# Two-layer transformer: gated FFN, Fourier mixing, neighbourhood and latent attention

A Trainium2 kernel in Tile, and a series of changes to it. Each change is traced through the code, then its result is given.

The residual stays in SBUF as eight tiles `xk`, and the operands of `mm3` are split into a high and a low `F32R` part, so that it builds one product from three TensorE matmuls. In `ffn`, each `Mat` forms one 256 by `2 * nh` tile of the gate or up projection with seven Strassen-style products over the blocks that `wnorm` prepares. `ready` applies `Silu`, multiplies gate by up and writes one half of an activation pair into the four-buffer pool `ap`. The generators `dsteps` and `steps` are advanced from the end of `product`, so the down projection and the modulation vectors are woven between the products. Tile derives the waits between engines from the order in which the code reads and writes each tile, and a tile's slot returns after its last recorded access.

## The inputs

The reference program's inputs, by name, type and shape:

~~~text
x: float32 [1, 512, 1024]
c: float32 [1, 1024]
ctx: float32 [1, 256, 1024]
c_ctx: float32 [1024]
ada_w: float32 [2, 1024, 9216]
ada_b: float32 [2, 9216]
norm_g: float32 [2, 3, 1024]
ffn_w_gate: float32 [2, 2, 1024, 2816]
ffn_w_up: float32 [2, 2, 1024, 2816]
ffn_w_down: float32 [2, 2, 2816, 1024]
ab_w_in: float32 [1, 1024, 2048]
ab_rpb: float32 [1, 8, 15, 31]
ab_w_out: float32 [1, 1024, 1024]
mla_w_in: float32 [1, 1024, 576]
mla_g_q: float32 [1, 384]
mla_g_kv: float32 [1, 128]
mla_w_uq: float32 [1, 384, 1536]
mla_w_uk: float32 [1, 128, 1024]
mla_w_uv: float32 [1, 128, 1024]
mla_w_o: float32 [1, 1024, 1024]
final_g: float32 [1024]
~~~

## The kernel

This version passes the check below. Parts that the changes do not touch are left out, as marked.

~~~python
from contextlib import ExitStack, contextmanager
import numpy as np
import concourse.bass as bass
import concourse.tile as tile
from concourse import mybir
from concourse.masks import make_identity
F32 = mybir.dt.float32
F32R = mybir.dt.float32r
AF = mybir.ActivationFunctionType
ALU = mybir.AluOpType
AX = mybir.AxisListType
P = 128
D = 1024
KD = D // P
SEQ = 512
CTX = 256
T = SEQ + CTX
FF = 2816
NF = FF // P
EPS = 1e-6
NEG = -1e30
LAT = (0, SEQ, 0)
CTXG = (SEQ, CTX, 1)
BOTH = (LAT, CTXG)
HALVES = ((0, 256, 0), (256, 256, 0))
NH = 260
NC = 130
def _program(tc, A, stages=None):
    nc = tc.nc
    es = ExitStack()
    PS = bass.MemoryType.PSUM
    def pool(name, bufs, stack=es, **kw):
        return stack.enter_context(tc.tile_pool(name=name, bufs=bufs, **kw))
# ... lines 34 to 40 left out
    def psum_scope(**tags):
        with ExitStack() as st:
            old = dict(psum)
            for tag, bufs in tags.items():
                psum[tag] = pool("ps_" + tag, bufs, st, space=PS)
            yield
            psum.clear()
            psum.update(old)
    def bgt():
        return psum["bg"].tile([P, 1024], F32, name="bg")
    def smt(tag="sm"):
        return psum[tag].tile([P, 512], F32, name=tag)
    ident = const.tile([P, P], F32, name="ident")
    make_identity(nc, ident)
    ones = const.tile([P, P], F32, name="ones")
    nc.vector.memset(ones, 1.0)
    eps = const.tile([P, 1], F32, name="eps")
    nc.vector.memset(eps, EPS)
    def cload(name, shape):
        t = const.tile(shape, F32, name="c_" + name)
        nc.scalar.dma_start(t, A[name])
        return t
# ... lines 63 to 68 left out
    sc = const.tile([P, KD, 2], F32, name="sc")
    nc.scalar.activation(sc, cond, AF.Silu)
    def make_sel(p):
        sel = p.tile([P, KD, 4, 32], F32R, name="sel")
        nc.vector.memset(sel.bitcast(F32), 0.0)
        for q in range(4):
            nc.scalar.copy(sel[:, :, q, 0:2], sc)
            nc.vector.tensor_tensor(sel[:, :, q, 2:4], sc, sel[:, :, q, 0:2].bitcast(F32), op=ALU.subtract)
        return sel
    onesel = const.tile([P, 2, 4, 32], F32R, name="onesel")
# ... lines 79 to 82 left out
    for k in range(KD):
        xk.append(const.tile([P, T], F32, name=f"x{k}"))
    def xload(k, g):
        sl = slice(g[0], g[0] + g[1])
        nc.sync.dma_start(xk[k][:, sl], A["xT"][k][:, sl])
    mod = [[const.tile([P, KD, 2], F32, name=f"mod{l}_{m}") for m in range(9)] for l in range(2)]
    amul = [[const.tile([P, KD, 2], F32, name=f"am{l}_{j}") for j in range(3)] for l in range(2)]
    def split(hi, lo, src, eng=None):
        nc.scalar.copy(hi, src)
        (eng or nc.vector).tensor_tensor(lo, src, hi.bitcast(F32), op=ALU.subtract)
    def wsplit(src, cols=512):
        hi = wp.tile([P, 512], F32R, name="whi")
        lo = wp.tile([P, 512], F32R, name="wlo")
        split(hi[:, :cols], lo[:, :cols], src)
        return hi, lo
    def wraw(src, ring=None):
        w = (ring or w32p).tile([P, 512], F32, name="w32")
        w = w[:, :src.shape[-1]]
        nc.sync.dma_start(w, src)
        return w
    def wload(src, ring=None):
        cols = src.shape[-1]
        out = []
        for c in range(0, cols, 512):
            n = min(512, cols - c)
            out.append(wsplit(wraw(src[:, c:c + n], ring), n))
        return out
    def wcols(w, c0, n=P):
        t, o = divmod(c0, 512)
        return [z[:, o:o + n] for z in w[t]]
    def mod_done(l, m):
        j, kind = divmod(m, 3)
        if kind == 1:
            nc.vector.scalar_tensor_tensor(amul[l][j], mod[l][m], 1.0, ng[:, 3 * l + j],
                                           op0=ALU.add, op1=ALU.mult)
        if kind == 2 and j != 1:
            nc.vector.tensor_scalar(mod[l][m], mod[l][m], 0.5, None, op0=ALU.mult)
    def mod_spread(l, m, ps, ncol, tpool, half=None):
        cols = 1024 if half is None else 512
        k0 = 4 * (half or 0)
        ks = slice(k0, k0 + cols // P)
        t = tpool.tile([P, cols], F32, name="gt", bufs=1)
        nc.vector.transpose(t, ps)
        tv = t.rearrange("p (n q j) -> p n q j", q=4, j=32)
        for q in range(4):
            r = slice(32 * q, 32 * q + 32)
            o = mod[l][m][r, ks]
            nc.vector.tensor_tensor(o, tv[r, :, q, 0:2], adab[r, l, m * KD + ks.start:m * KD + ks.stop, :],
                                    op=ALU.add)
            if ncol == 4:
                nc.vector.tensor_tensor(o, o, tv[r, :, q, 2:4], op=ALU.add)
        if half != 0:
            mod_done(l, m)
    def gemv_first(sel, tpool, ring):
        for m in (1, 0):
            ps = bgt()
            for k in range(KD):
                w = wload(A["ada_w"][0, k * P:(k + 1) * P, m * D:(m + 1) * D], ring=ring)
                xload(k, LAT if m == 1 else CTXG)
                st_ = sel[:, k].rearrange("p a b -> p (a b)")
                for half in range(2):
                    c = slice(half * 512, (half + 1) * 512)
                    nc.tensor.matmul(ps[:, c], st_, w[half][0], start=(k == 0), stop=False)
                    nc.tensor.matmul(ps[:, c], st_, w[half][1], start=False, stop=(k == KD - 1))
            mod_spread(0, m, ps, 4, tpool)
    def graw(src, p):
        w = p.tile([P, 512], F32, name="gw", bufs=2)
        nc.sync.dma_start(w, src)
        return w
    def gemv(l, m, acc_pool):
        for half in range(2):
            cols = slice(m * D + half * 512, m * D + (half + 1) * 512)
            acc = [acc_pool.tile([P, 512], F32, name=f"gacc{v}", bufs=1) for v in range(2)]
            for k in range(KD):
                w = graw(A["ada_w"][l, k * P:(k + 1) * P, cols], acc_pool)
                for v in range(2):
                    if k == 0:
                        nc.vector.tensor_scalar(acc[v], w, sc[:, k, v:v + 1], None, op0=ALU.mult)
                    else:
                        nc.vector.scalar_tensor_tensor(acc[v], w, sc[:, k, v:v + 1], acc[v],
                                                       op0=ALU.mult, op1=ALU.add)
                if k < KD - 1:
                    yield
            ps = smt("nr")
            for v in range(2):
                hi, lo = wsplit(acc[v])
                st_ = onesel[:, v].rearrange("p a b -> p (a b)")
                nc.tensor.matmul(ps, st_, hi, start=(v == 0), stop=False)
                nc.tensor.matmul(ps, st_, lo, start=False, stop=(v == 1))
            mod_spread(l, m, ps, 2, acc_pool, half)
            yield
    def gemv_pe(l, m, acc_pool, sel):
        for half in range(2):
            cols = slice(m * D + half * 512, m * D + (half + 1) * 512)
            ps = smt("nr")
            for k in range(KD):
                hi, lo = wsplit(graw(A["ada_w"][l, k * P:(k + 1) * P, cols], acc_pool))
                st_ = sel[:, k].rearrange("p a b -> p (a b)")
                nc.tensor.matmul(ps, st_, hi, start=(k == 0), stop=False)
                nc.tensor.matmul(ps, st_, lo, start=False, stop=(k == KD - 1))
                if k < KD - 1:
                    yield
            mod_spread(l, m, ps, 4, acc_pool, half)
            yield
    def rms_rows(srcs, n, dim, np_, adder=None, tag="sm"):
        adder = adder or nc.vector
        acc = np_.tile([P, 512], F32, name="acc", bufs=2)
        for i, s in enumerate(srcs):
            if i == 0:
                nc.scalar.activation(acc[:, :n], s, AF.Square)
            else:
                sq = np_.tile([P, 512], F32, name="sq", bufs=2)
# ... lines 195 to 200 left out
        st = tiny.tile([P, 12], F32, name="st")
# ... lines 202 to 209 left out
        dg = np_.tile([P, 512], F32, name="dg", bufs=1)
# ... lines 211 to 215 left out
    def norm(l, j, groups, hh, hl, np_):
        a = amul[l][j]
        sh = mod[l][3 * j]
        def one(t0, n, v, tag):
            with tc.high_priority(offset=400):
                pb = rms_rows([xk[k][:, t0:t0 + n] for k in range(KD)], n, D, np_, nc.gpsimd, tag)
            for k in range(KD):
                s = slice(t0, t0 + n)
                tmp = np_.tile([P, 512], F32, name="tmp", bufs=2)
                nc.vector.scalar_tensor_tensor(tmp[:, :n], xk[k][:, s], a[:, k, v:v + 1], pb[:, :n],
                                               op0=ALU.mult, op1=ALU.mult)
                hi, lo = hx(hh, k, t0, n), hx(hl, k, t0, n)
                nc.scalar.activation(hi, tmp[:, :n], AF.Identity, bias=sh[:, k, v:v + 1])
                nc.vector.scalar_tensor_tensor(lo, tmp[:, :n], sh[:, k, v:v + 1], hi.bitcast(F32),
                                               op0=ALU.add, op1=ALU.subtract)
        for i, (t0, n, v) in enumerate(groups):
            one(t0, n, v, "sm" if i else "nr")
    def mm3(out, whi, wlo, xhi, xlo, first=True, last=True, more=False):
        nc.tensor.matmul(out, whi, xhi, start=first, stop=False, skip_group_check=more)
        nc.tensor.matmul(out, whi, xlo, start=False, stop=False, skip_group_check=more)
        nc.tensor.matmul(out, wlo, xhi, start=False, stop=last, skip_group_check=more)
    def proj(outs, wts, hh, hl, groups, group_major=False):
        both = list(zip(outs, wts))
        if group_major:
            order = [(k, groups[0], b) for k in range(KD) for b in both]
            order += [(k, g, b) for g in groups[1:] for b in both for k in range(KD)]
        else:
            order = [(k, g, b) for k in range(KD) for g in groups for b in both]
        for k, (t0, n, v), (ps, w) in order:
            mm3(ps[:, t0:t0 + n], *wcols(w, k * P), hx(hh, k, t0, n), hx(hl, k, t0, n),
                k == 0, k == KD - 1)
    def down(acts, wts, gate, groups, ds=range(KD)):
        na = len(acts)
        for d in ds:
            pd = [smt() for _ in groups]
            for p, (t0, n, v) in zip(pd, groups):
                s = slice(t0, t0 + n)
                for i in range(na):
                    mm3(p[:, :n], *wcols(wts[i], d * P), acts[i][0][:, s], acts[i][1][:, s],
                        i == 0, i == na - 1)
                nc.vector.scalar_tensor_tensor(xk[d][:, s], p[:, :n], gate[:, d, v:v + 1], xk[d][:, s],
                                               op0=ALU.mult, op1=ALU.add)
    def hpool(stack):
        hp = [pool(f"hp{g}", 1, stack) for g in range(2)]
        out = []
        for z in "hl":
            out.append([[hp[g].tile([P, n], F32R, name=f"h{z}{g}{k}") for k in range(KD)]
                        for g, n in enumerate((SEQ, CTX))])
        return out
    def hx(h, k, t0, n):
        return h[0][k][:, t0:t0 + n] if t0 < SEQ else h[1][k][:, t0 - SEQ:t0 - SEQ + n]
    def wblocks(nh, hp):
        return {nm: ([hp.tile([P, nh], F32R, name=f"{nm}h{k}") for k in range(4)], [None] * 4)
                for nm in ("B11", "B21", "B22", "T1", "T2", "T3", "T4")}
    def wnorm(l, j, groups, nh, B, hp, cp, np_):
        a = amul[l][j]
        sh = mod[l][3 * j]
        raw = {}
        def stage(name, k, kk, c0, c1, t0, v, pb, o=0):
            if (name, k) not in raw:
                raw[name, k] = (cp.tile([P, nh], F32, name="c") if name == "B21" else
                                hp.tile([P, nh], F32, name=f"r{name}{k}"))
            dst = raw[name, k][:, o:o + c1 - c0]
            nc.vector.scalar_tensor_tensor(dst, xk[kk][:, c0:c1], a[:, kk, v:v + 1], pb[:, c0 - t0:c1 - t0],
                                           op0=ALU.mult, op1=ALU.mult)
            nc.scalar.activation(dst, dst, AF.Identity, bias=sh[:, kk, v:v + 1])
        def block(name, k, src, home=None):
            tag = f"r{home}{k}" if home else f"{name}l{k}"
            B[name][1][k] = hp.tile([P, nh], F32R, name=f"{name}l{k}", tag=tag)
            split(B[name][0][k], B[name][1][k], raw[src, k])
        def sub(eng, k, dst, x, y):
            eng.tensor_tensor(raw[dst, k], raw[x, k], raw[y, k], op=ALU.subtract)
        def rms(t0, n, v, tag):
            with tc.high_priority(offset=400):
                return rms_rows([xk[k][:, t0:t0 + n] for k in range(KD)], n, D, np_, nc.gpsimd, tag)
        (t0, n, v), (t1, n1, v1) = groups
        pb = rms(t0, n, v, "nr")
        for h, nm in enumerate(("B11", "B21")):
            for k in range(4):
                stage(nm, k, 4 * h + k, 0, nh, 0, v, pb)
                block(nm, k, nm)
        if n > nh:
            for h, nm in enumerate(("B12", "B22")):
                for k in range(4):
                    stage(nm, k, 4 * h + k, nh, n, 0, v, pb)
        pb = rms(t1, n1, v1, "sm")
        yield
        for k in range(4):
            stage("B12", k, k, t1, t1 + n1, t1, v1, pb, t1 - nh)
            stage("B22", k, 4 + k, t1, t1 + n1, t1, v1, pb, t1 - nh)
            block("B22", k, "B22")
            sub(nc.vector, k, "B11", "B12", "B11")
            sub(nc.gpsimd, k, "B12", "B22", "B12")
            sub(nc.vector, k, "B22", "B22", "B11")
            block("T1", k, "B11")
        for k in range(4):
            sub(nc.gpsimd, k, "B21", "B21", "B22")
        yield
        for name, src, home in (("T2", "B22", "B11"), ("T3", "B12", "B22"), ("T4", "B21", "B12")):
            for k in range(4):
                block(name, k, src, home)
            yield
    def ffn(l, s, groups, parts, mods=(), first=False):
        n_all = sum(g[1] for g in groups)
        nh = n_all // 2
        np2 = NF // 2
        wi = 2 * l + s
        gate = mod[l][6 * s + 2]
        halves = (slice(0, nh), slice(nh, 2 * nh))
        with ExitStack() as st:
            if first:
                with ExitStack() as s0:
                    gemv_first(make_sel(pool("selp", 1, s0)), pool("g0", 1, s0), pool("ring", 14, s0))
            ap = pool("ap", 4, st, side="right")
            hp = pool("hp", 1, st)
            sp = pool("sp", 2, st)
            cp = pool("cp", 8, st)
            B = wblocks(nh, hp)
            with ExitStack() as s0:
                prep = wnorm(l, 2 * s, parts, nh, B, hp, cp, pool("np", 1, s0, side="right"))
                next(prep)
            gs = ExitStack()
            if first:
                sel = make_sel(pool("selp", 1, gs, side="right"))
            gp = [pool("gp", 1, gs, side="right")]
            acts = {}
            def steps():
                if first:
                    yield from gemv_pe(l, 2, gp[0], sel)
                    gs.close()
                    gp[0] = pool("gp", 1, gs, side="right")
                for (l_, m_) in mods:
                    yield from gemv(l_, m_, gp[0])
            pump = steps()
            rate = 2 * KD * len(mods) / (14.0 * (np2 - 1 - first))
            done = [0.0]
            live = []
            def tick(j):
                if not live:
                    return
                done[0] += 2 * KD / 13.0 if first and j == 1 else rate
                while done[0] >= 1:
                    next(pump, None)
                    done[0] -= 1
            class Mat:
                def __init__(self, kind, j, mate=None):
                    self.kind, self.j, self.mate = kind, j, mate
                    a11, a12 = self.load(0)
                    self.src = {1: a11, 2: a12, 3: a12, 6: a11}
                    self.xy = bgt()
                    self.X, self.Y = self.xy[:, 0:nh], self.xy[:, 512:512 + nh]
                    self.c, self.val, self.did = {}, {}, set()
                def load(self, i):
                    src = A["ffn_gu"][wi, self.kind, 2 * self.j + i]
                    return [wraw(src[:, t * 512:(t + 1) * 512]) for t in range(2)]
                def sums(self):
                    a21, a22 = self.load(1)
                    s1 = sp.tile([P, 512], F32, name="s")
                    nc.gpsimd.tensor_tensor(s1, a21, a22, op=ALU.add)
                    nc.gpsimd.tensor_tensor(a21, self.src[1], a21, op=ALU.subtract)
                    self.src.update({4: a22, 5: s1, 7: a21})
                def ctile(self):
                    return cp.tile([P, nh], F32, name="c")
                def product(self, p, w=None):
                    if p == 5:
                        self.sums()
                    w = [w or wsplit(self.src[p])]
                    if p == 5:
                        nc.gpsimd.tensor_tensor(self.src[6], self.src[5], self.src[6], op=ALU.subtract)
                    if {2, 5} <= self.did | {p} and p in (2, 5):
                        nc.gpsimd.tensor_tensor(self.src[3], self.src[3], self.src[6], op=ALU.subtract)
                    if p == 2:
                        self.Z = smt()[:, 0:nh]
                    out = {1: self.X, 5: self.Y, 2: self.Z if p == 2 else None, 6: self.X, 3: self.Y,
                           7: self.X, 4: self.X}[p]
                    hh, hl = B[{1: "B11", 2: "B21", 3: "B22", 4: "T4", 5: "T1", 6: "T2", 7: "T3"}[p]]
                    for k in range(4):
                        mm3(out, *wcols(w, k * P), hh[k], hl[k], k == 0 and p in (1, 2, 5), k == 3, p in (3, 4, 6, 7))
                    self.did.add(p)
                    if p in (1, 5, 6):
                        self.c[p] = self.ctile()
                        nc.scalar.copy(self.c[p], out)
                    if p == 2:
                        self.combine(0, 1, self.Z)
                    if p in (3, 6) and {3, 6} <= self.did:
                        self.combine(1, 6, self.Y)
                    if p == 7:
                        self.combine(3, 5, self.X)
                    if p == 4:
                        self.ready(2, self.X)
                    tick(self.j)
                    dstep(2 if first and self.j == 2 else 1)
                def combine(self, q, p, ps):
                    nc.vector.tensor_tensor(self.c[p], ps, self.c[p], op=ALU.add)
                    self.ready(q, self.c[p])
                def ready(self, q, v):
                    if self.kind == 0:
                        g = v if q != 2 else self.ctile()
                        nc.scalar.activation(g, v, AF.Silu)
                        self.val[q] = g
                        return
                    i = 2 * self.j + q // 2
                    if i not in acts:
                        acts[i] = (ap.tile([P, T], F32R, name="ah"), ap.tile([P, T], F32R, name="al"))
                    ah, al = [t[:, halves[q % 2]] for t in acts[i]]
                    a32 = self.mate.val[q]
                    nc.vector.tensor_tensor(a32, a32, v, op=ALU.mult)
                    split(ah, al, a32)
            def dw(fs):
                out = [[] for _ in fs]
                for t in range(2):
                    for o, i in zip(out, fs):
                        o.append(wsplit(wraw(A["ffn_d"][wi, i][:, t * 512:(t + 1) * 512])))
                return out
            def dsteps(fs):
                ws = [[] for _ in fs]
                for t in range(2):
                    for w, i in zip(ws, fs):
                        w.append(wsplit(wraw(A["ffn_d"][wi, i][:, t * 512:(t + 1) * 512])))
                    for d in range(4 * t, 4 * t + 4):
                        down([acts[i] for i in fs], ws, gate, groups, (d,))
                        yield
                for i in fs:
                    del acts[i]
            queue = []
            def dstep(n):
                for _ in range(n):
                    while queue and next(queue[0], 0) == 0:
                        queue.pop(0)
            g = Mat(0, 0)
            u = Mat(1, 0, g)
            for step in ("g1", "g2", "u1", "u2", "", "g5", "g3", "", "g6", "u5", "u3", "u6", "", "g7", "u7", "",
                         "g4", "u4"):
                if step:
                    (g if step[0] == "g" else u).product(int(step[1]))
                else:
                    next(prep)
            prev = None
            live.append(1)
            for j in range(1, np2):
                if first and j == 2:
                    queue.append(dsteps((0, 1)))
                g = Mat(0, j)
                g.product(1)
                if prev:
                    prev.product(4)
                g.product(5)
                if j < np2 - 1 and not (first and j == 1):
                    queue.append(dsteps((2 * j - 2, 2 * j - 1)))
                for p in (2, 6, 3, 7):
                    g.product(p)
                u = Mat(1, j, g)
                u.product(1)
                g.product(4)
                for p in (5, 2, 6, 3, 7):
                    u.product(p)
                prev = u
            for _ in pump:
                pass
            gs.close()
            fs = range(2 * (np2 - 2), NF)
            w4 = wsplit(u.src[4])
            ws = dw(fs[:2])
            down([acts[i] for i in fs[:2]], ws[:2], gate, parts[:1], range(0, 4))
            u.product(4, w4)
            down([acts[i] for i in fs[:2]], ws[:2], gate, parts[:1], range(4, 8))
            ws += dw(fs[2:])
            down([acts[i] for i in fs[2:]], ws[2:], gate, parts[:1])
            down([acts[i] for i in fs], ws, gate, parts[1:])
    def fnet():
        dq = [[dram.tile([P, T], F32, name=f"dq{c}_{i}") for i in range(2)] for c in range(4)]
        dk = [[dram.tile([P, T], F32, name=f"dk{c}_{i}") for i in range(2)] for c in range(4)]
        st = ExitStack()
        ap = pool("ap", 4, st, side="right")
        vst = ExitStack()
        a_acts = []
        with ExitStack() as s1:
            np_ = pool("np", 1, s1)
            hh, hl = hpool(s1)
            norm(0, 1, BOTH, hh, hl, np_)
            with ExitStack() as s2:
                tb = pool("tb", 1, s2)
                ft = pool("ft", 1, s2)
                qp = pool("qp", 1, s2)
                cdh = tb.tile([P, 256], F32R, name="cdh")
                cdl = tb.tile([P, 256], F32R, name="cdl")
                cnh = tb.tile([P, 4, 2, NH], F32R, name="cnh")
                cnl = tb.tile([P, 4, 2, NH], F32R, name="cnl")
                cch = tb.tile([P, 2, 2, NC], F32R, name="cch")
                ccl = tb.tile([P, 2, 2, NC], F32R, name="ccl")
                def tload(hi, lo, src):
                    cols = src.shape[-1]
                    for c in range(0, cols, 416):
                        z = slice(c, min(c + 416, cols))
                        split(hi[:, z], lo[:, z], wraw(src[:, z]), nc.gpsimd)
                def tables():
                    tload(cdh, cdl, A["t_cd"])
                    tload(cnh.rearrange("p t a b -> p (t a b)"), cnl.rearrange("p t a b -> p (t a b)"), A["t_cn"])
                    tload(cch.rearrange("p t a b -> p (t a b)"), ccl.rearrange("p t a b -> p (t a b)"), A["t_cc"])
                def project(cs, group_major=False):
                    w = [wload(A["ab_in"][c]) for c in cs]
                    p = [bgt() for _ in cs]
                    proj(p, w, hh, hl, BOTH, group_major)
                    return p
                def qk(c, which, pq=None):
                    if pq is None:
                        pq, = project([4 + 4 * which + c])
                    qh = qp.tile([P, T], F32R, name="qh")
                    ql = qp.tile([P, T], F32R, name="ql")
                    if which == 0:
# ... lines 526 to 528 left out
                        for i, t in enumerate((qh, ql)):
# ... lines 530 to 532 left out
                            nc.gpsimd.dma_start(dq[c][i][:, 448:768], tb_[:, 448:768])
                    else:
                        split(qh, ql, pq[:, :T])
                        for i, t in enumerate((qh, ql)):
                            nc.gpsimd.dma_start(dk[c][i], t.bitcast(F32))
                def fourier(pu):
                    uh = ft.tile([P, T], F32R, name="uh")
                    ul = ft.tile([P, T], F32R, name="ul")
                    split(uh, ul, pu[:, :T])
                    ah = ap.tile([P, T], F32R, name="ah")
                    al = ap.tile([P, T], F32R, name="al")
                    for (base, nt, ch, cl, m, half) in ((0, 4, cnh, cnl, NH, 260), (SEQ, 2, cch, ccl, NC, 129)):
                        abh = ft.tile([P, 1024], F32R, name="abh")
                        abl = ft.tile([P, 1024], F32R, name="abl")
# ... lines 547 to 560 left out
                        qs = np_.tile([P, 512], F32, name="tmp", bufs=2)
                        nc.scalar.copy(qs[:, :m], pq[1][:, 0:m])
                        n = nt * P
                        a32 = np_.tile([P, 512], F32, name="sq", bufs=2)
                        nc.vector.tensor_tensor(a32[:, 0:half], pq[0][:, 0:half], qs[:, 0:half], op=ALU.subtract)
                        rv = slice(259, 7, -1) if base == 0 else slice(127, 0, -1)
                        nc.vector.tensor_tensor(a32[:, half:n], pq[0][:, rv], qs[:, rv], op=ALU.add)
                        split(ah[:, base:base + n], al[:, base:base + n], a32[:, :n])
                    a_acts.append((ah, al))
                for g in range(4):
                    pq = None
                    if g == 0:
                        pu, pq = project([0, 4], True)
                        tables()
                    else:
                        pu, = project([g])
                    fourier(pu)
                    qk(g, 0, pq)
                    qk(g, 1)
            vp = pool("vp", 1, vst, side="right")
            V = vp.tile([P, 6, 8, P], F32R, name="V")
            for half in range(2):
                wv = [wload(A["ab_v"][half, kk]) for kk in range(2)]
                for tp2 in range(3):
                    pv = smt()
# ... lines 586 to 596 left out
    def na(state):
        st, ap, a_acts, vst, V, dq, dk = state
        gate = mod[0][5]
        with ExitStack() as s3:
            kp = pool("kp", 3, s3)
            np2 = pool("np2", 3, s3)
            pp = pool("pp", 2, s3)
            op = pool("op", 1, s3)
            lo_h, hi_h = slice(0, 64), slice(64, 128)
            def stacks(c, e):
                hs = slice(64 * e, 64 * e + 64)
                q = kp.tile([P, T], F32R, name="qs")
                qb = q.bitcast(F32)
                nc.sync.dma_start(qb[hs], dq[c][0][hs])
                nc.sync.dma_start(qb[hi_h if e == 0 else lo_h], dq[c][1][hs])
                kt = kp.tile([P, T], F32R, name="kd")
                kb = kt.bitcast(F32)
                nc.sync.dma_start(kb[lo_h], dk[c][0][hs])
                nc.sync.dma_start(kb[hi_h], dk[c][0][hs])
                return q, kt
            def head(h, qs, qr, kd, kl, dst, o32):
                bt = np2.tile([P, 2, 256], F32, name="bt", bufs=2)
                nc.sync.dma_start(bt, A["na_bias"][h])
                pTh = pp.tile([P, 4, 512], F32R, name="pTh")
                pTl = pp.tile([P, 4, 512], F32R, name="pTl")
                kdc = kd[:, 0:SEQ].rearrange("p (c b) -> p c b", b=P)
                klc = kl[:, 0:SEQ].rearrange("p (c b) -> p c b", b=P)
                for b in range(4):
# ... lines 625 to 631 left out
                    s = np2.tile([P, 256], F32, name="s")
# ... lines 633 to 639 left out
                    t = tiny.tile([P, 8], F32, name="t8")
# ... lines 641 to 643 left out
                    p = np2.tile([P, 512], F32, name="p")
# ... lines 645 to 649 left out
                    dg = np2.tile([P, P], F32, name="dg")
# ... lines 651 to 662 left out
                t = tiny.tile([P, 8], F32, name="t8")
                nc.vector.tensor_reduce(t[:, 0:2], ps.rearrange("p (b k) -> p b k", b=2), op=ALU.max, axis=AX.X,
                                        negate=True)
                p = np2.tile([P, 512], F32, name="p")
# ... lines 667 to 672 left out
                for b in range(2):
                    dg = np2.tile([P, P], F32, name="dg")
# ... lines 675 to 678 left out
                ch = pp.tile([P, 512], F32R, name="ch", bufs=1)
                cl = pp.tile([P, 512], F32R, name="cl", bufs=1)
# ... lines 681 to 692 left out
                ot = op.tile([P, 512], F32, name="ot")
# ... lines 694 to 701 left out
                ot = op.tile([P, 512], F32, name="ot")
                nc.scalar.copy(ot[dst, 0:256], po[64:128, 0:256])
                nc.vector.tensor_tensor(o32[dst, SEQ:T], po[0:64, 0:256], ot[dst, 0:256], op=ALU.add)
            def na_pair(c):
                kl = kp.tile([P, T], F32R, name="kl", bufs=2)
                o32 = op.tile([P, T], F32, name="o32")
                for e in range(2):
                    q, kt = stacks(c, e)
                    if e == 0:
                        nc.sync.dma_start(kl.bitcast(F32), dk[c][1])
                    hs = slice(64 * e, 64 * e + 64)
                    head(2 * c + e, q, hs, kt, kl, hs, o32)
                return o32
            def oact(o32):
                ah = ap.tile([P, T], F32R, name="ah")
                al = ap.tile([P, T], F32R, name="al")
                split(ah, al, o32)
                return ah, al
            def dwt(f0):
                return [wload(A["ab_out"][f0 + i]) for i in range(2)]
# ... lines 722 to 738 left out
    def mla():
# ... lines 740 to 742 left out
        with ExitStack() as st:
            ap = pool("ap", 3, st, side="right")
            cp = pool("cp", 1, st, side="right")
            kvh = cp.tile([P, T], F32R, name="kvh")
            kvl = cp.tile([P, T], F32R, name="kvl")
            krh = cp.tile([P, T], F32R, name="krh")
            krl = cp.tile([P, T], F32R, name="krl")
            cth = cp.tile([P, 6, P], F32R, name="cth")
            ctl = cp.tile([P, 6, P], F32R, name="ctl")
            sq_ = ExitStack()
            rp_ = pool("rcp", 1, sq_, side="right")
            cqh = [rp_.tile([P, SEQ], F32R, name=f"cqh{i}") for i in range(3)]
            cql = [rp_.tile([P, SEQ], F32R, name=f"cql{i}") for i in range(3)]
            cos = rp_.tile([P, SEQ], F32, name="cos")
            sin = rp_.tile([P, SEQ], F32, name="sin")
            nc.scalar.dma_start(cos, A["t_cos"])
            nc.scalar.dma_start(sin, A["t_sin"])
            def rope(dst, src, tp):
                shf = tp.tile([P, SEQ], F32, name="shf", bufs=1)
                nc.vector.stream_shuffle(shf, src, [*range(16, 32), *range(16)])
                nc.vector.tensor_tensor(shf, shf, sin, op=ALU.mult)
                nc.vector.tensor_tensor(dst, src, cos, op=ALU.mult)
                nc.vector.tensor_tensor(dst, dst, shf, op=ALU.add)
            with ExitStack() as s1:
# ... lines 767 to 770 left out
                def zproj(cs, grps):
                    w = [wload(A["mla_in"][c]) for c in cs]
                    p = [bgt() for _ in cs]
                    proj(p, w, hh, hl, grps)
                    return p
                p = zproj([0, 1], (LAT,))
                zq = [zp.tile([P, SEQ], F32, name=f"zq{i}") for i in range(3)]
# ... lines 778 to 781 left out
                for i in range(3):
                    tmp = np_.tile([P, 512], F32, name="tmp", bufs=2)
# ... lines 784 to 786 left out
                kv32 = zp.tile([P, T], F32, name="kv32")
                nc.scalar.copy(kv32, pkv[:, :T])
                pr, = zproj([4], BOTH)
                zr = zp.tile([P, T], F32, name="zr")
# ... lines 791 to 797 left out
                kr32 = zp.tile([P, SEQ], F32, name="kr32")
# ... lines 799 to 809 left out
            with ExitStack() as s2:
                qp = pool("qp", 1, s2)
                def queries(c):
# ... lines 813 to 820 left out
                    qnh = qp.tile([P, 1024], F32R, name="qnh")
                    qnl = qp.tile([P, 1024], F32R, name="qnl")
# ... lines 823 to 828 left out
                    zr_ = qp.tile([P, SEQ], F32, name="zr_")
                    nc.scalar.copy(zr_, pr_)
                    r32 = qp.tile([P, SEQ], F32, name="r32")
                    rope(r32, zr_, qp)
                    qre = qa.tile([P, SEQ], F32R, name=f"qre{c}")
                    qro = qa.tile([P, SEQ], F32R, name=f"qro{c}")
# ... lines 835 to 838 left out
                    qph = qa.tile([P, 1024], F32R, name=f"qph{c}")
                    qpl = qa.tile([P, 1024], F32R, name=f"qpl{c}")
# ... lines 841 to 850 left out
            def attend(c):
                w = wraw(A["mla_ukv"][c][:, 256:512])
                uvh = up.tile([P, 256], F32R, name="uvh")
                uvl = up.tile([P, 256], F32R, name="uvl")
# ... lines 855 to 857 left out
                for e in range(2):
                    qr = hi_h if e else lo_h
                    qs = qro if e else qre
                    ah = ap.tile([P, SEQ], F32R, name="ah")
                    al = ap.tile([P, SEQ], F32R, name="al")
                    for hb in range(2):
                        pTh = pp.tile([P, 6, 256], F32R, name="pTh")
                        pTl = pp.tile([P, 6, 256], F32R, name="pTl")
                        for b2 in range(2):
# ... lines 867 to 879 left out
                            t = tiny.tile([P, 8], F32, name="t8")
                            nc.vector.tensor_reduce(t[:, 0:1], ps[:, :T], op=ALU.max, axis=AX.X)
                            nc.vector.tensor_scalar(t[:, 1:2], t[:, 0:1], -scale, None, op0=ALU.mult)
                            p = bp.tile([P, T], F32, name="p")
# ... lines 884 to 886 left out
                            dg = bp.tile([P, P], F32, name="dg")
# ... lines 888 to 899 left out
                        oh = bp.tile([P, 256], F32R, name="oh")
                        ol = bp.tile([P, 256], F32R, name="ol")
# ... lines 902 to 917 left out
    def final():
        with ExitStack() as st:
            np_ = pool("np", 1, st)
            fp = pool("fp", 4, st)
            for (t0, n, v) in HALVES:
                sl = slice(t0, t0 + n)
                pb = rms_rows([xk[k][:, sl] for k in range(KD)], n, D, np_, nc.gpsimd, "sm" if t0 else "nr")
                for k in range(KD):
                    o = fp.tile([P, 512], F32, name="o")
                    nc.vector.scalar_tensor_tensor(o[:, :n], xk[k][:, sl], fg[:, k:k + 1], pb[:, :n],
                                                   op0=ALU.mult, op1=ALU.mult)
                    nc.sync.dma_start(A["out"][k][:, sl], o[:, :n])
# ... lines 930 to 961 left out
def _perm(a):
    return a.reshape(8, 64, -1).transpose(1, 0, 2).reshape(512, -1)
# ... lines 964 to 1009 left out
def _colunits(w):
    r, c = w.shape
    return w.reshape(r // P, P, c // P, P).transpose(2, 1, 0, 3).reshape(c // P, P, r)
def _layout(i):
    A = {}
# ... lines 1015 to 1047 left out
def kernel(**inputs):
    import concourse.bacc as bacc
    from concourse.bass_utils import run_bass_kernel_spmd
    arrays = _layout(inputs)
    nc = bacc.Bacc("TRN2", target_bir_lowering=False, num_devices=1)
    A = {n: nc.dram_tensor("in_" + n, a.shape, F32, kind="ExternalInput").ap() for n, a in arrays.items()}
    A["out"] = nc.dram_tensor("out", (KD, P, SEQ), F32, kind="ExternalOutput").ap()
    with tile.TileContext(nc) as tc:
        _program(tc, A)
    r = run_bass_kernel_spmd(nc, [{"in_" + n: a for n, a in arrays.items()}], core_ids=[0])
    o = r.results[0]["out"].reshape(D, SEQ).T.reshape(64, 8, D).transpose(1, 0, 2).reshape(1, SEQ, D)
    return np.ascontiguousarray(o)
~~~

## The check

Each version is built for the chip and then run in the instruction-level simulator with its race detector on. The run must end, and the outputs must be finite and agree with the reference within bounds. A version can fail by a data race (a PSUM bank conflict among them), a semaphore race, a deadlock, NaN or inf, wrong values, a read of memory that it has not written, or a refusal by the build. The simulator fills memory that was never written with NaN and refuses most reads of bytes that still belong to an earlier tile. Tile gives a tile its slot at its first write; tiles of one tag take their slots in the order in which the code first writes them, while other ready work may be reordered; a deadlock over slots is found when the kernel is built.

## Change 1, to the kernel above

~~~diff
--- before.py
+++ after.py
@@ -264,12 +264,11 @@
         return out
     def hx(h, k, t0, n):
         return h[0][k][:, t0:t0 + n] if t0 < SEQ else h[1][k][:, t0 - SEQ:t0 - SEQ + n]
-    def wblocks(nh, hp):
-        return {nm: ([hp.tile([P, nh], F32R, name=f"{nm}h{k}") for k in range(4)], [None] * 4)
-                for nm in ("B11", "B21", "B22", "T1", "T2", "T3", "T4")}
-    def wnorm(l, j, groups, nh, B, hp, cp, np_):
+    def wnorm(l, j, groups, nh, hp, cp, np_):
         a = amul[l][j]
         sh = mod[l][3 * j]
+        B = {nm: ([hp.tile([P, nh], F32R, name=f"{nm}h{k}") for k in range(4)], [None] * 4)
+             for nm in ("B11", "B21", "B22", "T1", "T2", "T3", "T4")}
         raw = {}
         def stage(name, k, kk, c0, c1, t0, v, pb, o=0):
             if (name, k) not in raw:
@@ -299,7 +298,6 @@
                 for k in range(4):
                     stage(nm, k, 4 * h + k, nh, n, 0, v, pb)
         pb = rms(t1, n1, v1, "sm")
-        yield
         for k in range(4):
             stage("B12", k, k, t1, t1 + n1, t1, v1, pb, t1 - nh)
             stage("B22", k, 4 + k, t1, t1 + n1, t1, v1, pb, t1 - nh)
@@ -310,11 +308,13 @@
             block("T1", k, "B11")
         for k in range(4):
             sub(nc.gpsimd, k, "B21", "B21", "B22")
-        yield
-        for name, src, home in (("T2", "B22", "B11"), ("T3", "B12", "B22"), ("T4", "B21", "B12")):
-            for k in range(4):
-                block(name, k, src, home)
-            yield
+        for k in range(4):
+            block("T2", k, "B22", "B11")
+        for k in range(4):
+            block("T3", k, "B12", "B22")
+        for k in range(4):
+            block("T4", k, "B21", "B12")
+        return B
     def ffn(l, s, groups, parts, mods=(), first=False):
         n_all = sum(g[1] for g in groups)
         nh = n_all // 2
@@ -330,10 +330,8 @@
             hp = pool("hp", 1, st)
             sp = pool("sp", 2, st)
             cp = pool("cp", 8, st)
-            B = wblocks(nh, hp)
             with ExitStack() as s0:
-                prep = wnorm(l, 2 * s, parts, nh, B, hp, cp, pool("np", 1, s0, side="right"))
-                next(prep)
+                B = wnorm(l, 2 * s, parts, nh, hp, cp, pool("np", 1, s0, side="right"))
             gs = ExitStack()
             if first:
                 sel = make_sel(pool("selp", 1, gs, side="right"))
@@ -376,10 +374,10 @@
                     self.src.update({4: a22, 5: s1, 7: a21})
                 def ctile(self):
                     return cp.tile([P, nh], F32, name="c")
-                def product(self, p, w=None):
+                def product(self, p):
                     if p == 5:
                         self.sums()
-                    w = [w or wsplit(self.src[p])]
+                    w = [wsplit(self.src[p])]
                     if p == 5:
                         nc.gpsimd.tensor_tensor(self.src[6], self.src[5], self.src[6], op=ALU.subtract)
                     if {2, 5} <= self.did | {p} and p in (2, 5):
@@ -444,24 +442,21 @@
                         queue.pop(0)
             g = Mat(0, 0)
             u = Mat(1, 0, g)
-            for step in ("g1", "g2", "u1", "u2", "", "g5", "g3", "", "g6", "u5", "u3", "u6", "", "g7", "u7", "",
-                         "g4", "u4"):
-                if step:
-                    (g if step[0] == "g" else u).product(int(step[1]))
-                else:
-                    next(prep)
+            for ps in ((1, 2), (5, 6, 3), (7,), (4,)):
+                for m in (g, u):
+                    for p in ps:
+                        m.product(p)
             prev = None
             live.append(1)
             for j in range(1, np2):
-                if first and j == 2:
-                    queue.append(dsteps((0, 1)))
+                if j < np2 - 1 and not (first and j == 1):
+                    for i in ((0, 1) if first and j == 2 else (j - 1,)):
+                        queue.append(dsteps((2 * i, 2 * i + 1)))
                 g = Mat(0, j)
                 g.product(1)
                 if prev:
                     prev.product(4)
                 g.product(5)
-                if j < np2 - 1 and not (first and j == 1):
-                    queue.append(dsteps((2 * j - 2, 2 * j - 1)))
                 for p in (2, 6, 3, 7):
                     g.product(p)
                 u = Mat(1, j, g)
@@ -474,10 +469,9 @@
                 pass
             gs.close()
             fs = range(2 * (np2 - 2), NF)
-            w4 = wsplit(u.src[4])
             ws = dw(fs[:2])
             down([acts[i] for i in fs[:2]], ws[:2], gate, parts[:1], range(0, 4))
-            u.product(4, w4)
+            u.product(4)
             down([acts[i] for i in fs[:2]], ws[:2], gate, parts[:1], range(4, 8))
             ws += dw(fs[2:])
             down([acts[i] for i in fs[2:]], ws[2:], gate, parts[:1])
~~~

The change makes `wnorm` an ordinary function that finishes all blocks before the first products, regroups those products, queues `dsteps` at the top of a `j` iteration, and splits the last `u.src[4]` inside `product`. Two things are to be checked: whether `prev.product(4)` writes its half of `acts[2 * j - 1]` before any `dsteps` matmul reads it, and whether `wp` has a slot for that split after `dw(fs[:2])`.

In an up `Mat`, `ready` writes `acts[2 * self.j + q // 2]` at columns `halves[q % 2]`. For the `Mat` of iteration `j - 1`, `product(7)` calls `ready` with `q` 3: it creates `acts[2 * j - 1]` and fills `halves[1]`. Only `product(4)`, with `q` 2, fills `halves[0]`, and that is `prev.product(4)` in iteration `j`. The append now stands above `g.product(1)`, and each `product` ends in `dstep`.

With `first` set, `j == 2` makes 27 steps, enough for its two generators, so at `j == 3` the front of `queue` is `dsteps((4, 5))`. The end of `g.product(1)` runs its first step, and `down` reads all columns of `acts[5]`. `prev.product(4)` comes on the following lines. That `ah` is the sixth in a pool of four, so its columns `0:nh` still hold an earlier `ah`. A chip would multiply stale numbers.

At the tail, `dw(fs[:2])` keeps four splits and `product` adds a fifth. The unchanged last `down` needs eight at once, so `wp` has room.

Verdict: it reads memory that it has not written, or goes out of bounds.

Result: the version read memory that it had not written, or went out of bounds.

~~~text
RuntimeError: Attempt to read data for sbuf tensor ah_2138 (id: 477) accessed memory that's potentially conflicting with
  - ah_1011 (line 417, 
~~~

## Change 2, to the kernel above

~~~diff
--- before.py
+++ after.py
@@ -460,8 +460,6 @@
                 if prev:
                     prev.product(4)
                 g.product(5)
-                if j < np2 - 1 and not (first and j == 1):
-                    queue.append(dsteps((2 * j - 2, 2 * j - 1)))
                 for p in (2, 6, 3, 7):
                     g.product(p)
                 u = Mat(1, j, g)
~~~

The change removes from the `j` loop the statement that queues `dsteps((2 * j - 2, 2 * j - 1))` after `g.product(5)`. Two things are to be checked: whether every pair in `acts` is still multiplied by its `ffn_d` rows and added to `xk`, and whether each `ah` and `al` slot of the four-buffer pool `ap` is released before a later pair needs it.

In `ffn`, `down` is called from `dsteps` and from the tail after the `j` loop. The tail takes `fs = range(2 * (np2 - 2), NF)`; with `np2` equal to 11 these are indices 18 to 21. The one statement left that fills `queue` is `queue.append(dsteps((0, 1)))`, under `if first and j == 2:`. A call without `first` therefore finds `queue` empty at every `dstep`, and indices 0 to 17 never meet `A["ffn_d"][wi, i]`: 18 of 22 blocks of 128 rows. With `first` set, 0 and 1 are served and 2 to 17 are lost.

The `ah` and `al` tiles of the lost indices are still written by `ready`, and `ah` is read inside `split` to form `al`. A tile's slot returns after its last recorded access, whatever the dictionary `acts` keeps. With no matmul as reader, that is the `split` of the tile's second half, so the four buffers of `ap` come free in turn. The calls run to their end, and `xk` lacks most of the feed-forward sum.

Verdict: it gives wrong values.

Result: the version gave wrong values.

~~~text
output 0 (1, 512, 1024): relative error 1.269e+00 (under 2e-2 is asked for); farthest at (0, 289, 488): -14.442623138427734 for 12.452775955200195
~~~

## Change 3, to the kernel above

~~~diff
--- before.py
+++ after.py
@@ -453,8 +453,6 @@
             prev = None
             live.append(1)
             for j in range(1, np2):
-                if first and j == 2:
-                    queue.append(dsteps((0, 1)))
                 g = Mat(0, j)
                 g.product(1)
                 if prev:
~~~

The change removes the statement that queues `dsteps((0, 1))` at `j == 2` when `first` is set. Two things are to be checked: whether the product of `acts[0]` and `acts[1]` with their `ffn_d` rows still reaches `xk` in that call, and whether the `ap` slots of those two pairs of tiles are released before later `ah` and `al` tiles need them.

In the call with `first` set, `not (first and j == 1)` is false at `j == 1`, so that iteration queues nothing. From `j == 2` to `j == 9` the remaining append queues `dsteps((2 * j - 2, 2 * j - 1))`, which covers (2, 3) to (16, 17). The tail takes `fs = range(2 * (np2 - 2), NF)`, 18 to 21. The removed statement alone named (0, 1). The opening products of `Mat(0, 0)` and `Mat(1, 0, g)` still fill `acts[0]` and `acts[1]`, yet no `down` receives them. The sum over `FF` is short by 256 of 2816 rows for all eight `xk`.

The last access to the tiles of indices 0 and 1 is now the `split` of their second halves, in `u.product(6)` and `u.product(4)` of the opening. Their slots in `ap` return there, although the dictionary keeps both keys. The pair of `j == 2` finds them free, and (2, 3) is read only after `prev.product(4)` has completed it. Nothing blocks, and the call leaves a finite but incomplete `xk`.

Verdict: it gives wrong values.

Result: the version gave wrong values.

~~~text
output 0 (1, 512, 1024): relative error 6.121e-01 (under 2e-2 is asked for); farthest at (0, 326, 860): -6.564151763916016 for 8.483092308044434
~~~
